# A change to a kernel

A Trainium2 kernel in raw Bass for eight cores. Each change is traced through the code before it is run; then its result is given, and at the end why.

## The inputs

From the reference program:

~~~python
D_MODEL = 1024
BATCH = 8
SEQ = 2048
DEPTH = 4
GRID_W = 64
CTX_LEN = 256
N_MIXERS = 3
Q_BLOCK = 128
ROPE_THETA = 10000.0
EPS = 1e-6
N_MOD = 6
FFN_HIDDEN = -(-(8 * D_MODEL) // (3 * 256)) * 256
CONV_WIDTH = 3
GQA_HEAD_DIM = 128
GQA_HEADS = D_MODEL // GQA_HEAD_DIM
GQA_KV_HEADS = max(GQA_HEADS // 4, 1)
GQA_GROUP = GQA_HEADS // GQA_KV_HEADS
GQA_SCALE = GQA_HEAD_DIM ** -0.5
MLA_HEADS = D_MODEL // 128
MLA_NOPE = 128
MLA_ROPE = 64
MLA_V = 128
MLA_KV_RANK = D_MODEL // 4
MLA_Q_RANK = 3 * MLA_KV_RANK
MLA_SCALE = (MLA_NOPE + MLA_ROPE) ** -0.5
N_A = (DEPTH + 2) // 3
N_B = (DEPTH + 1) // 3
N_C = DEPTH // 3
def setup_inputs(seed: int = 0) -> dict:
    key = jax.random.key(seed)
    ks = iter(jax.random.split(key, 40))
    D = D_MODEL
    f32 = jnp.float32
    def w(shape, fan_in, mult=1.0):
        return jax.random.normal(next(ks), shape, f32) * (mult * fan_in ** -0.5)
    def gain(shape):
        return 1.0 + 0.02 * jax.random.normal(next(ks), shape, f32)
    return {
        'x': jax.random.normal(next(ks), (BATCH, SEQ, D), f32),
        'c': jax.random.normal(next(ks), (BATCH, D), f32),
        'ctx': jax.random.normal(next(ks), (BATCH, CTX_LEN, D), f32),
        'c_ctx': jax.random.normal(next(ks), (D,), f32),
        'ada_w': w((DEPTH, D, N_MOD * D), D, 0.5),
        'ada_b': 0.02 * jax.random.normal(next(ks), (DEPTH, N_MOD * D), f32),
        'norm1_g': gain((DEPTH, D)),
        'norm2_g': gain((DEPTH, D)),
        'ffn_w1': w((DEPTH, D, FFN_HIDDEN), D),
        'ffn_w3': w((DEPTH, D, FFN_HIDDEN), D),
        'ffn_w2': w((DEPTH, FFN_HIDDEN, D), FFN_HIDDEN),
        'conv_w_in': w((N_A, D, 3 * D), D),
        'conv_w': w((N_A, CONV_WIDTH, D), CONV_WIDTH),
        'conv_w_out': w((N_A, D, D), D),
        'gqa_wq': w((N_B, D, GQA_HEADS * GQA_HEAD_DIM), D),
        'gqa_wk': w((N_B, D, GQA_KV_HEADS * GQA_HEAD_DIM), D),
        'gqa_wv': w((N_B, D, GQA_KV_HEADS * GQA_HEAD_DIM), D),
        'gqa_q_norm': gain((N_B, GQA_HEAD_DIM)),
        'gqa_k_norm': gain((N_B, GQA_HEAD_DIM)),
        'gqa_wo': w((N_B, GQA_HEADS * GQA_HEAD_DIM, D), GQA_HEADS * GQA_HEAD_DIM),
        'mla_w_dq': w((N_C, D, MLA_Q_RANK), D),
        'mla_q_norm': gain((N_C, MLA_Q_RANK)),
        'mla_w_uq': w((N_C, MLA_Q_RANK, MLA_HEADS * (MLA_NOPE + MLA_ROPE)), MLA_Q_RANK),
        'mla_w_dkv': w((N_C, D, MLA_KV_RANK + MLA_ROPE), D),
        'mla_kv_norm': gain((N_C, MLA_KV_RANK)),
        'mla_w_ukv': w((N_C, MLA_KV_RANK, MLA_HEADS * (MLA_NOPE + MLA_V)), MLA_KV_RANK),
        'mla_wo': w((N_C, MLA_HEADS * MLA_V, D), MLA_HEADS * MLA_V),
        'final_g': gain((D,)),
    }
~~~

## The kernel

This version passes the check below. Parts that the changes do not touch are left out, as marked.

~~~python
import contextlib
import numpy as np
import ml_dtypes
import concourse.bass as bass
import concourse.mybir as mybir
from concourse.bass_utils import run_bass_kernel_spmd
F32 = mybir.dt.float32
BF16 = mybir.dt.bfloat16
AF = mybir.ActivationFunctionType
ALU = mybir.AluOpType
D = 1024
NT = 2304
NCTX = 256
SEQ = 2048
# ... lines 15 to 17 left out
TCH = [(0, 256), (256, 512), (768, 512), (1280, 512), (1792, 512)]
# ... lines 19 to 27 left out
VOFF = {"c": 0, "cctx": 8, "adab": 16, "n1g": 208, "n2g": 240, "convw": 272, "fing": 320,
# ... lines 29 to 32 left out
def u_at(l, c, n):
    t0 = TCH[n][0]
# ... lines 35 to 40 left out
    for n, (t0, sz) in enumerate(TCH):
# ... lines 42 to 51 left out
    def up(self, event):
        n = self.n
        self.n += 1
        self.where[event] = (n // self.SPAN, n % self.SPAN + 1)
        return (self.sems[n // self.SPAN] if self.sems else None, 1)
    def at(self, event):
        if not self.sems:
            return (None, 0)
        i, v = self.where[event]
        return (self.sems[i], v)
# ... lines 62 to 65 left out
    def wait_ge(self, sem, value):
        if value > 0 and self.met.get(id(sem), 0) < value:
            self.e.wait_ge(sem, value)
            self.met[id(sem)] = value
class Slots:
    def __init__(self, n):
        self.n = n
        self.left = [None] * n
        self.turn = {}
    def take(self, left_by, among=None):
        among = tuple(among) if among is not None else tuple(range(self.n))
        t = self.turn.get(among, 0)
        self.turn[among] = t + 1
        i = among[t % len(among)]
        before = self.left[i]
        self.left[i] = left_by
        return i, before
class Quiet:
    def wait_ge(self, *a, **k):
        return self
    then_inc = matmul = transpose = activation = tensor_tensor = tensor_scalar = wait_ge
    scalar_tensor_tensor = tensor_copy = reciprocal = memset = dma_start = wait_ge
class Plan:
    MAIN = (0, 1, 2, 3, 4, 5)
    FILL = (6, 7)
    def __init__(self):
        self.order = []
        self.loads = []
        self.bank = Slots(8)
        self.tf = Slots(3)
        self.tb = Slots(4)
        self.ob = Slots(2)
        self.pp = Slots(3)
        self.rs = Slots(2)
# ... lines 100 to 107 stand in the diff
        self.norm_begun = set()
        self.norm_done = set()
        self.turned = set()
        self.mod_done = {l: 0 for l in range(DEPTH)}
        self.build()
    def piece(self, kind, **k):
        k["kind"] = kind
        self.order.append(k)
        return k
    def load_w(self, src, rows, cols):
        slot = len(self.loads) % NW
# ... lines 119 to 122 left out
        self.loads.append(w)
        return w
    def ps(self, left_by, among=None):
        return self.bank.take(left_by, among if among is not None else self.MAIN)
    def ps2(self, left_by, firsts):
        b, bf = self.bank.take(left_by, firsts)
# ... lines 129 to 154 stand in the diff
            wt = self.load_w(("ada_w", l, 0, fc * 128), D, 128)
            ev = ("act", "mod", l, fc)
            b, bf = self.ps(ev)
            wt["last"] = ("pe", "mod", l, fc)
            self.piece("mod", l=l, fc=fc, w=wt, b=b, bf=bf)
# ... lines 160 to 171 left out
        key = (l, s, n)
        if key not in self.squared:
# ... lines 174 to 195 left out
        while (l, s, n) not in self.norm_done:
            self.step("out")
    def split(self, l, s, chunks):
        early = [n for n in chunks if (l, s, n) in self.norm_done]
# ... lines 200 to 205 left out
    def ffn(self, l, chunks, then):
        early, late = self.split(l, 1, chunks)
# ... lines 208 to 211 left out
        for gi, grp in enumerate(FGROUPS):
# ... lines 213 to 223 left out
            first = 2 if gi == 0 and early and late else 0
            if first:
                ws = [w13(f) for f in grp[:first]]
                for part in (early, late):
# ... lines 228 to 234 stand in the diff
                    f13(fi, f, *ws, n)
                self.pump(2)
            passes = self.halves(chunks) if gi == 2 else [list(chunks)]
# ... lines 238 to 262 left out
    def conv(self, l, chunks):
        j = l // 3
        early, late = self.split(l, 0, chunks)
# ... lines 266 to 315 left out
        for pi, pchunks in enumerate(self.halves(chunks)):
            for d in range(8):
                wt = self.load_w(("conv_w_out", j, 0, d * 128), D, 128)
                for n in pchunks:
# ... lines 320 to 327 left out
                    if pi == 1:
                        self.pump(1, ("out",))
                if pi == 0:
                    self.pump(1)
            while pending:
# ... lines 333 to 339 stand in the diff
            for n in chunks:
# ... lines 341 to 347 stand in the diff
                    if h > 0:
                        self.complete("next", heads[h]["gen"])
                    if h + 1 < 8:
                        heads[h + 1]["gen"] = self.spawn("next", heads[h + 1]["make"]())
                key = (l, h, n, p)
                it = self.piece("s", l=l, h=h, n=n, p=p, kparts=heads[h]["kparts"], qparts=heads[h]["qparts"],
                                scale=heads[h]["scale"])
                it["b"] = self.ps2(("act", "p") + key, (0, 2))
                it["pp"] = self.pp.take(("pe", "pv") + key)
                done.append(it["pp"][0])
            if i >= KV_LAG:
                h, n, p, pairs = stream[i - KV_LAG]
                if p == 0:
                    ob, obf = self.ps2(("dve", "on", l, h, n), (4,))
                self.piece("pv", l=l, h=h, n=n, p=p, pp=done[i - KV_LAG], v=heads[h]["v"], obf=obf,
                           first=p == 0, last=p == pairs - 1)
                if p == pairs - 1:
                    o = self.ob.take(("pe", "otr", l, h, n))
# ... lines 366 to 385 stand in the diff
        if ("wo", l, h) not in self.pair_w:
            self.pair_w[("wo", l, h)] = [self.load_w((wname, 0, (h - 1 + q) * 128, 0), 128, 1024) for q in range(2)]
        wo = self.pair_w[("wo", l, h)]
        for d in range(8):
# ... lines 390 to 404 stand in the diff
            yield from self.gen_norm(l, 1, n)
    def gen_pnr(self, l, who, wt, gcol, plane, order=(1, 2, 3, 4, 0)):
        slots = {}
# ... lines 408 to 441 stand in the diff
                self.need_norm(l, 0, chunk_of(j * 128))
            it = self.piece("gv", l=l, g=g, j0=j0, nj=nj, w=wt)
            it["b"] = self.ps(("act", "gv", l, g, j0), self.side_banks)
            wt["last"] = ("pe", "gv", l, g, j0)
            yield
    def gqa(self, l, chunks):
        early, late = self.split(l, 0, chunks)
        self.piece("tables", l=l, which=0)
        QP = (10, 11, 12, 13)
        self.pair_w = {}
        self.projected = set()
        def make(h):
            def gen():
                wq = self.load_w(("gqa_wq", 0, 0, h * 128), D, 128)
                yield from self.gen_pnr(l, ("q", h), wq, VOFF["gqn"], QP[h % 4])
            return gen
        heads = {h: {"make": make(h), "kparts": [8 + h // 4], "qparts": [QP[h % 4]], "v": h // 4,
                     "scale": 128.0 ** -0.5} for h in range(8)}
# ... lines 460 to 472 stand in the diff
            wt = self.load_w(("mla_w_uq", 0, 0, h * 192), 768, 128)
            for n in chunks:
                while h >= 3 and ((h - 3) // 2, n) not in self.projected:
                    self.step("out")
                it = self.piece("mk", l=l, h=h, n=n, w=wt, src=tuple(range(8, 14)), plane=self.mla_q(h), what="Q",
# ... lines 478 to 483 left out
            slots = {}
            for i in range(len(cl) + 2):
                if i < len(cl):
                    n = cl[i]
                    key = (l, ("pe", h), n)
                    it = self.piece("mpe", l=l, who=("pe", h), n=n, w=wt, src=tuple(range(8, 14)))
                    it["b"] = self.ps(("act", "mpe") + key, self.side_banks)
# ... lines 491 to 497 stand in the diff
                    yield
        if kv:
            wt = self.load_w(("mla_w_ukv", 0, 0, h * 256), 256, 256)
            for n in ALL5:
                it = self.piece("mk", l=l, h=h, n=n, w=wt, src=(14, 15), plane=par, what="K",
# ... lines 503 to 513 left out
    def mla(self, l, chunks):
        early, late = self.split(l, 0, ALL5)
        self.piece("tables", l=l, which=1)
        self.pair_w = {}
        self.projected = set()
        for which, (wname, cols, base, gcol, parts) in enumerate((
                ("mla_w_dq", 6, 8, VOFF["mqn"], ([n for n in early if n], late)), ("mla_w_dkv", 2, 14, VOFF["mkvn"], (ALL5,)))):
# ... lines 521 to 544 left out
        wt = self.load_w(("mla_w_dkv", 0, 0, 256), D, 64)
# ... lines 546 to 552 left out
        for n in (1, 2, 3, 4):
            it = [x for x in self.order[-5 - n:] if x["kind"] == "mpe" and x["n"] == n][0]
            self.rope_piece(l, "kpe", n, 64, it["qn"][0], 6, ("act", "mpe", l, "kpe", n), 2)
        for plane in (6, 4, 5):
            self.piece("zero", l=l, plane=plane)
        def make(h):
            return lambda: self.gen_mla_head(l, h, chunks, True, True)
        heads = {h: {"make": make(h), "kparts": [h % 2, 6], "qparts": [self.mla_q(h), 4 + h % 2], "v": h % 2,
# ... lines 561 to 567 stand in the diff
        yield
        for t in range(4):
            for half in range(2):
                it = self.piece("fx", n=n, t=t, half=half)
# ... lines 572 to 575 left out
    def build(self):
# ... lines 577 to 586 left out
        for l in range(DEPTH):
            kind = l % 3
            chunks = ALL5 if l < 2 else lat
# ... lines 590 to 599 left out
def _rope_tables():
    rows = np.repeat(np.arange(SEQ // 64, dtype=np.float32), 64)
# ... lines 602 to 634 left out
class Program:
# ... lines 636 to 667 left out
    def up(self, *event):
        return self.tally[event[0]].up(event)
    def at(self, event):
        if event is None:
            return (None, 0)
        return self.tally[event[0]].at(event)
    def pl(self, i, n):
        t0, sz = TCH[n]
        return self.PL[:, i, t0:t0 + sz]
# ... lines 677 to 682 left out
    def vt(self, i):
        return self.VT[:, i:i + 1]
    def sp_program(self, e):
        w = Waiter(e)
        e.dma_start(out=self.ident[:], in_=self.ident_d).then_inc(self.s_const, 16)
        e.dma_start(out=self.CB[:], in_=self.cb_d).then_inc(self.s_const, 16)
        for it in self.plan.order:
# ... lines 690 to 698 left out
                e.dma_start(out=self.XST[:, j % 4, :], in_=src).then_inc(self.s_x[j % 4], 16)
            elif k == "tables":
                l, base = it["l"], 2 * it["which"]
# ... lines 702 to 708 stand in the diff
                n, t, half = it["n"], it["t"], it["half"]
                slot = it["o"][0]
                w.wait_ge(*self.at(("act" if half == 0 else "dve", "fo", n, half, t)))
                r0 = TCH[n][0] - NCTX + t * 128
# ... lines 713 to 715 left out
        for slot in sorted(self.out_n):
# ... lines 717 to 724 left out
    def pool_program(self, e):
        w = Waiter(e)
        for ld in self.plan.loads:
            name, i, r0, c0 = ld["src"]
# ... lines 729 to 732 left out
    def pe_program(self, e):
# ... lines 734 to 736 left out
        def weights(ld):
            w.wait_ge(self.s_w[ld["slot"]], ld["val"])
            return self.wv(ld)
        for it in self.plan.order:
# ... lines 741 to 757 left out
            elif k == "mod":
# ... lines 759 to 764 left out
                m.then_inc(*self.up("pe", "mod", l, fc))
            elif k == "nss":
# ... lines 767 to 770 left out
                for c in range(8):
                    w.wait_ge(*self.at(it["sq"][c]))
                    m = e.matmul(self.PS[b][:, 0:sz], ones, self.pl(h_base(l, s) + c, n), start=c == 0, stop=c == 7)
                m.then_inc(*self.up("pe", "ss", l, s, n))
            elif k == "fss":
                n = it["n"]
                t0 = TCH[n][0]
# ... lines 778 to 839 left out
            elif k == "proj":
# ... lines 841 to 850 left out
                m.then_inc(*self.up("pe", "po", l, part, d, n))
# ... lines 852 to 861 left out
            elif k == "pnr2":
                l, who, n = it["l"], it["who"], it["n"]
                sz = TCH[n][1]
                b, bf = it["b"]
# ... lines 866 to 871 stand in the diff
                b, bf = it["b"]
                w.wait_ge(*self.at(it["ready"]))
                w.wait_ge(*self.at(bf))
                e.matmul(self.PS[b][0:rows, 0:sz], self.CB[0:rows, it["rm"], 0:rows], self.TB[it["src"]][0:rows, 0:sz],
                         start=True, stop=True).then_inc(*self.up("pe", "rot", l, who, n))
# ... lines 877 to 888 left out
            elif k == "s":
# ... lines 890 to 894 left out
                else:
                    w.wait_ge(*self.at(("act", "mk", l, h, "Q", n)))
                    w.wait_ge(*self.at(("dve", "rope", l, ("pe", h), n)))
# ... lines 898 to 901 left out
                for t in range(2):
# ... lines 903 to 906 left out
                    else:
                        w.wait_ge(*self.at(("act", "mk", l, h, "K", tn)))
                        w.wait_ge(*self.at(("dve", "rope", l, "kpe", tn) if tn else ("act", "mpe", l, "kpe", 0)))
# ... lines 910 to 991 left out
    def act_program(self, e):
        w = Waiter(e)
        for it in self.plan.order:
# ... lines 995 to 1011 left out
            elif k == "sq":
                l, s, n, c = it["l"], it["s"], it["n"], it["c"]
                if it["eng"] == "act":
                    for ev in self.x_ready(l, s, n, c):
                        w.wait_ge(*self.at(ev))
                    t0, sz = TCH[n]
                    e.activation(self.pl(h_base(l, s) + c, n), self.XT[:, c, t0:t0 + sz], AF.Square).then_inc(*self.up("act", "sq", l, s, n, c))
            elif k == "nr":
# ... lines 1020 to 1024 left out
                e.activation(b, b, AF.Ln, scale=1.0 / D, bias=self.epsT[:, 0:1]).then_inc(*self.up("act", "ln", l, s, n))
                w.wait_ge(*self.at(("act", "ln", l, s, n)))
                e.activation(b, b, AF.Exp, scale=-0.5).then_inc(*self.up("act", "r", l, s, n))
            elif k == "nap":
# ... lines 1029 to 1031 left out
                w.wait_ge(*self.at(("act", "mod", l, (3 * s) * 8 + 7)))
                w.wait_ge(*self.at(("dve", "mp", l, s)))
                for q in range(2):
                    c = it["c"] + q
                    w.wait_ge(*self.at(("dve", "hm", l, s, n, c)))
                    e.activation(self.pl(h_base(l, s) + c, n), self.TF[it["tm"][q][0]][:, 0:sz], AF.Identity,
                                 scale=self.MOD[:, l, (3 * s + 1) * 8 + c, j:j + 1], bias=self.MOD[:, l, 3 * s * 8 + c, j:j + 1]).then_inc(*self.up("act", "h", l, s, n, c))
            elif k == "fss":
# ... lines 1040 to 1042 left out
                e.activation(b, b, AF.Ln, scale=1.0 / D, bias=self.epsT[:, 0:1]).then_inc(*self.up("act", "rln", n))
                w.wait_ge(*self.at(("act", "rln", n)))
                e.activation(self.RST[:, n - 1, :], b, AF.Exp, scale=-0.5).then_inc(*self.up("act", "rstd", n))
            elif k == "fx":
                n, t, half = it["n"], it["t"], it["half"]
                if half == 0:
                    slot, sf = it["o"]
                    w.wait_ge(*self.at_out(sf))
                    w.wait_ge(*self.at(("act", "rstd", n)))
                    w.wait_ge(*self.at(("pe", "fx", n, t, half)))
                    e.activation(self.FO[:, slot, :], self.PS[it["b"][0]][:, :], AF.Copy, scale=self.RST[:, n - 1, t:t + 1]).then_inc(*self.up("act", "fo", n, half, t))
            elif k == "f13":
                l, f, n = it["l"], it["f"], it["n"]
                sz = TCH[n][1]
                slot, sf = it["s1"]
                w.wait_ge(*self.at(sf))
                w.wait_ge(*self.at(("pe", "p1", l, f, n)))
                e.activation(self.TF[slot][:, 0:sz], self.PS[it["p1"][0]][:, 0:sz], AF.Silu).then_inc(*self.up("act", "s1", l, f, n))
            elif k == "cu":
                l, c, n = it["l"], it["c"], it["n"]
                sz = TCH[n][1]
                slot, sf = it["xs"]
                w.wait_ge(*self.at(sf))
                w.wait_ge(*self.at(("pe", "px", l, c, n)))
                e.activation(self.TF[slot][:, 0:sz], self.PS[it["px"][0]][:, 0:sz], AF.Copy).then_inc(*self.up("act", "xs", l, c, n))
            elif k == "cz":
# ... lines 1069 to 1071 left out
                slot, sf = it["a0"]
                w.wait_ge(*self.at(sf))
                w.wait_ge(*self.at(("dve", "pad", l)))
                w.wait_ge(*self.at(("dve", "u", l, c, n)))
                e.activation(self.TF[slot][:, 0:sz], self.FP[:, o - 1:o - 1 + sz], AF.Copy,
                             scale=self.vt(VOFF["convw"] + (l // 3) * 24 + c)).then_inc(*self.up("act", "a0", l, c, n))
            elif k == "pnr1":
                l, who, n = it["l"], it["who"], it["n"]
                sz = TCH[n][1]
                slot, sf = it["sq"]
# ... lines 1082 to 1096 stand in the diff
                e.activation(self.VX[:, g, j0:j0 + nj, 0:128], self.PS[it["b"][0]][:, 0:nj * 128].rearrange("p (t d) -> p t d", d=128),
                             AF.Copy).then_inc(*self.up("act", "gv", l, g, j0))
            elif k == "s":
# ... lines 1100 to 1102 left out
                slot, sf = it["pp"]
                w.wait_ge(*self.at(sf))
                w.wait_ge(*self.at(("pe", "s", l, h, n, p)))
                e.activation(self.PP[slot][:, :, 0:sz], self.PSA[:, b:b + 2, 0:sz], AF.Exp, scale=it["scale"]).then_inc(*self.up("act", "p", l, h, n, p))
            elif k == "mk":
# ... lines 1108 to 1110 left out
                e.activation(self.pl(it["plane"], n), self.PS[it["b"][0]][:, 0:sz], AF.Copy).then_inc(*self.up("act", "mk", l, h, it["what"], n))
            elif k == "mpe":
# ... lines 1113 to 1115 left out
                if n == 0:
                    e.activation(self.PL[0:64, 6, 0:sz], self.PS[it["b"][0]][0:64, 0:sz], AF.Copy).then_inc(*self.up("act", "mpe", l, who, n))
                    continue
                slot, sf = it["qn"]
                w.wait_ge(*self.at(sf))
                e.activation(self.TB[slot][0:64, 0:sz], self.PS[it["b"][0]][0:64, 0:sz], AF.Copy).then_inc(*self.up("act", "mpe", l, who, n))
            elif k == "lat":
# ... lines 1123 to 1125 left out
                slot, sf = it["sq"]
                w.wait_ge(*self.at(sf))
                w.wait_ge(*self.at(("pe", "latp", l, which, c, n)))
                e.activation(self.TB[slot][:, 0:sz], self.PS[b][:, 0:sz], AF.Square).then_inc(*self.up("act", "latq", l, which, c, n))
                e.activation(self.pl(it["plane"], n), self.PS[b][:, 0:sz], AF.Copy, scale=self.vt(it["gcol"])).then_inc(*self.up("act", "latc", l, which, c, n))
# ... lines 1131 to 1135 left out
    def act_rstd(self, e, w, b, summed, lnt, out, outf, nfeat, sz, evln, evr):
        slot, sf = lnt
        w.wait_ge(*self.at(("dve", "eps")))
        w.wait_ge(*self.at(sf))
        w.wait_ge(*self.at(summed))
        e.activation(self.TF[slot][:, 0:sz], self.PS[b][:, 0:sz], AF.Ln, scale=1.0 / nfeat, bias=self.epsT[:, 0:1]).then_inc(*self.up(*evln))
        w.wait_ge(*self.at(evln))
# ... lines 1143 to 1149 stand in the diff
            return [("dve", "xin", j), ("act", "xin", j)]
        if s == 0:
            return [("dve", "f2", l - 1, 2, c, n)]
        return [("dve", "po", l, {0: 0, 1: 3, 2: 3}[l % 3], c, n)]
    def dve_program(self, e):
        w = Waiter(e)
        e.memset(self.epsT[:], EPS).then_inc(*self.up("dve", "eps"))
        e.memset(self.VX[:, :, :, 128:129], 1.0).then_inc(*self.up("dve", "ones"))
        for it in self.plan.order:
# ... lines 1159 to 1168 left out
            elif k == "modp":
                l, sub = it["l"], it["sub"]
                v = 1 if sub == 0 else 4
                w.wait_ge(*self.at(("act", "mod", l, v * 8 + 7)))
# ... lines 1173 to 1178 left out
            elif k == "sq":
                l, s, n, c = it["l"], it["s"], it["n"], it["c"]
                if it["eng"] == "dve":
                    for ev in self.x_ready(l, s, n, c):
                        w.wait_ge(*self.at(ev))
                    t0, sz = TCH[n]
                    xa = self.XT[:, c, t0:t0 + sz]
                    e.tensor_tensor(self.pl(h_base(l, s) + c, n), xa, xa, ALU.mult).then_inc(*self.up("dve", "sq", l, s, n, c))
            elif k == "nap":
                l, s, n = it["l"], it["s"], it["n"]
                t0, sz = TCH[n]
                w.wait_ge(*self.at(("act", "r", l, s, n)))
                for q in range(2):
                    c = it["c"] + q
                    slot, sf = it["tm"][q]
                    w.wait_ge(*self.at(sf))
                    e.tensor_tensor(self.TF[slot][:, 0:sz], self.XT[:, c, t0:t0 + sz], self.PS[it["ss"][0]][:, 0:sz], ALU.mult).then_inc(*self.up("dve", "hm", l, s, n, c))
# ... lines 1196 to 1202 left out
            elif k == "fx":
                n, t, half = it["n"], it["t"], it["half"]
                if half == 1:
                    slot, sf = it["o"]
                    w.wait_ge(*self.at_out(sf))
                    w.wait_ge(*self.at(("act", "rstd", n)))
                    w.wait_ge(*self.at(("pe", "fx", n, t, half)))
                    e.tensor_scalar(self.FO[:, slot, :], self.PS[it["b"][0]][:, :], self.RST[:, n - 1, t:t + 1], None, ALU.mult).then_inc(*self.up("dve", "fo", n, half, t))
            elif k == "f13":
# ... lines 1212 to 1215 left out
                e.tensor_tensor(self.pl(8 - h_base(l, 1) + it["fi"], n), self.TF[it["s1"][0]][:, 0:sz], self.PS[it["p3"][0]][:, 0:sz], ALU.mult).then_inc(*self.up("dve", "g", l, f, n))
            elif k == "f2":
                l, gi, d, n = it["l"], it["gi"], it["d"], it["n"]
                t0, sz = TCH[n]
                w.wait_ge(*self.at(("pe", "f2", l, gi, d, n)))
                w.wait_ge(*self.at(("act", "mod", l, 40 + d)))
# ... lines 1222 to 1224 left out
                e.scalar_tensor_tensor(xa, self.PS[it["b"][0]][:, 0:sz], self.mod_gate(l, 1, d, n), xa, ALU.mult, ALU.add).then_inc(*self.up("dve", "f2", l, gi, d, n))
            elif k == "proj":
                l, part, d, n = it["l"], it["part"], it["d"], it["n"]
                t0, sz = TCH[n]
                w.wait_ge(*self.at(("pe", "po", l, part, d, n)))
                w.wait_ge(*self.at(("act", "mod", l, 16 + d)))
                if part > 0:
                    w.wait_ge(*self.at(("dve", "po", l, part - 1, d, n)))
                xa = self.XT[:, d, t0:t0 + sz]
                e.scalar_tensor_tensor(xa, self.PS[it["b"][0]][:, 0:sz], self.mod_gate(l, 0, d, n), xa, ALU.mult, ALU.add).then_inc(*self.up("dve", "po", l, part, d, n))
            elif k == "cpad":
# ... lines 1236 to 1238 left out
                else:
                    w.wait_ge(*self.at(("dve", "rope", 2, ("pe", 7), 4)))
                for i, col in enumerate((0, 257, 258, 2307) if l == 0 else (0, 2049, 2052, 4101)):
                    e.memset(self.FP[:, col:col + 1], 0.0).then_inc(*self.up("dve", "pad%d" % i if i < 3 else "pad", l))
            elif k == "cu":
# ... lines 1244 to 1253 left out
                e.tensor_tensor(self.FP[:, o:o + sz], self.PS[it["pc"][0]][:, 0:sz], self.TF[it["xs"][0]][:, 0:sz], ALU.mult).then_inc(*self.up("dve", "u", l, c, n))
            elif k == "cz":
# ... lines 1256 to 1263 left out
                e.scalar_tensor_tensor(self.TF[a1][:, 0:sz], self.FP[:, o:o + sz], self.vt(wc + 8), self.TF[a0][:, 0:sz],
                                       ALU.mult, ALU.add).then_inc(*self.up("dve", "a1", l, c, n))
                w.wait_ge(*self.at(it["a2"][1]))
                w.wait_ge(*self.at(("dve", "a1", l, c, n)))
                e.scalar_tensor_tensor(self.TF[a2][:, 0:sz], self.FP[:, o + 1:o + 1 + sz], self.vt(wc + 16), self.TF[a1][:, 0:sz],
                                       ALU.mult, ALU.add).then_inc(*self.up("dve", "a2", l, c, n))
# ... lines 1270 to 1304 stand in the diff
                slot, sf = it["o"]
                rc = self.RCP[:, slot, 0:nq, :]
                w.wait_ge(*self.at(("pe", "pv", l, h, n, 8 if n else 0)))
                e.reciprocal(rc, self.OPS[:, 0:nq, 128:129]).then_inc(*self.up("dve", "rc", l, h, n))
                w.wait_ge(*self.at(sf))
                w.wait_ge(*self.at(("dve", "rc", l, h, n)))
                e.tensor_tensor(self.OB[slot][:, 0:nq, :], self.OPS[:, 0:nq, 0:128], rc.to_broadcast([128, nq, 128]), ALU.mult).then_inc(*self.up("dve", "on", l, h, n))
            elif k == "otr":
# ... lines 1313 to 1315 left out
                e.tensor_copy(self.pl(it["plane"], n), self.PS[it["b"][0]][:, 0:sz]).then_inc(*self.up("dve", "ot", l, h, n))
# ... lines 1317 to 1320 left out
            elif k == "latr":
# ... lines 1322 to 1324 left out
                for c in range(it["cols"]):
                    pa = self.pl(it["base"] + c, n)
                    e.tensor_tensor(pa, pa, self.RS[it["rs"][0]][:, 0:sz], ALU.mult).then_inc(*self.up("dve", "lat", l, which, c, n))
            elif k == "zero":
                l, plane = it["l"], it["plane"]
                w.wait_ge(*self.at(("pe", "rot", l, "kpe", 4)))
                e.memset(self.PL[64:128, plane, :], 0.0).then_inc(*self.up("dve", "zero", l, plane))
    def build(self):
        nc = self.nc
        with contextlib.ExitStack() as st:
# ... lines 1335 to 1339 left out
            self.PL = sb("PL", [128, NPL, NT], BF16)
            FPT = sb("FP", [128, UW], F32)
            self.FP = FPT[:, :]
            self.TAB = FPT[:, 0:2 * SEQ].rearrange("p (u t) -> p u t", t=SEQ)
            self.XST = FPT[:, 0:2 * SEQ].rearrange("p (s t) -> p s t", t=1024)
            self.FO = FPT[:, 1024:4096].rearrange("p (s t) -> p s t", t=512)
            self.VX = sb("VX", [128, 2, 18, VP], BF16)
            self.WR = [sb("WR%d" % i, [128, 1024], BF16) for i in range(NW)]
            self.TF = [sb("TF%d" % i, [128, 512], F32) for i in range(3)]
            self.TB = [sb("TB%d" % i, [128, 512], BF16) for i in range(4)]
            self.OB = [sb("OB%d" % i, [128, 4, 128], BF16) for i in range(2)]
            self.PP = [sb("PP%d" % i, [128, 2, 512], BF16) for i in range(3)]
            self.RS = [sb("RS%d" % i, [128, 512], F32) for i in range(2)]
# ... lines 1353 to 1356 left out
            self.CB = sb("CB", [128, 4, 128], BF16)
# ... lines 1358 to 1360 left out
            self.epsT = sb("epsT", [128, 1], F32)
# ... lines 1362 to 1368 left out
            self.s_rope = sem("rope_in")
# ... lines 1370 to 1387 left out
        n, at = {}, {}
        for it in self.plan.order:
# ... lines 1390 to 1400 left out
def make_in_maps(inputs, cores):
    ident, cb, rope = _host_consts()
# ... lines 1403 to 1443 left out
~~~

## The check

Each version is built for the chip and then run in the instruction-level simulator with its race detector on. The run must end, and the outputs must be finite and agree with the reference within bounds. A version can fail by a data race, a semaphore race, a deadlock, NaN or inf, wrong values, a read of memory that it has not written, or a refusal by the build. The simulator fills memory that was never written with NaN and refuses most reads of bytes that still belong to an earlier tile.

## Change 1, to the kernel above

~~~diff
--- before.py
+++ after.py
@@ -100,8 +100,9 @@
         self.fo = Slots(6)
         self.w_last = [None] * NW
         self.w_count = [0] * NW
-        self.side = {"next": [], "val": [], "out": [], "mod": []}
+        self.side = {"next": [], "alt": [], "val": [], "out": [], "mod": []}
         self.turn = 0
+        self.clock = 0
         self.side_banks = self.MAIN
         self.squared = set()
         self.sq_by = {}
@@ -129,26 +130,31 @@
         bf2 = self.bank.left[b + 1]
         self.bank.left[b + 1] = left_by
         return b, (bf, bf2)
-    def spawn(self, line, gen):
-        self.side[line].append(gen)
+    def spawn(self, line, gen, delay=0):
+        self.side[line].append([gen, self.clock + delay])
         return gen
-    def step(self, line):
+    def step(self, line, early=True):
         q = self.side[line]
         while q:
+            if not early and q[0][1] > self.clock:
+                return False
             try:
-                next(q[0])
+                q[0][1] = self.clock + (next(q[0][0]) or 0)
                 return True
             except StopIteration:
                 q.pop(0)
         return False
-    def pump(self, k=1, lines=("next", "val", "out", "mod")):
-        for _ in range(k):
+    def pump(self, k=1, lines=("next", "val", "out", "mod"), early=True):
+        for got in range(k):
             for i in range(len(lines)):
                 self.turn += 1
-                if self.step(lines[self.turn % len(lines)]):
+                if self.step(lines[self.turn % len(lines)], early):
                     break
+            else:
+                return got
+        return k
     def complete(self, line, gen=None):
-        while self.side[line] and (gen is None or gen in self.side[line]):
+        while self.side[line] and (gen is None or gen in [x[0] for x in self.side[line]]):
             self.step(line)
     def gen_mod(self, l):
         for fc in range(48):
@@ -228,7 +234,7 @@
                     for fi in range(first):
                         for n in part:
                             f13(fi, grp[fi], *ws[fi], n)
-                            self.pump(2, ("out",))
+                            self.pump(3, ("out",))
             for fi, f in list(enumerate(grp))[first:]:
                 ws = w13(f)
                 for n in chunks:
@@ -333,7 +339,7 @@
                 self.square(*pending.pop(0))
             if pi == 0:
                 self.spawn_norms(l, 1, pchunks)
-    def attn(self, l, chunks, heads):
+    def attn(self, l, chunks, heads, rate):
         self.side_banks = self.FILL
         stream = []
         for h in range(8):
@@ -341,7 +347,9 @@
                 pairs = 1 if n == 0 else 9
                 stream += [(h, n, p, pairs) for p in range(pairs)]
         done = []
+        due = 0.0
         for i in range(len(stream) + KV_LAG):
+            self.clock += 1
             if i < len(stream):
                 h, n, p, pairs = stream[i]
                 if p == 0 and n == chunks[0]:
@@ -366,20 +374,19 @@
                     while o[1] is not None and o[1] not in self.turned:
                         self.step("out")
                     self.piece("ofin", l=l, h=h, n=n, o=o)
-                    self.spawn("out", self.gen_out(l, h, n, o[0], heads))
-            self.pump(1 + i % 2)
-        self.begin_norm1(l, chunks)
+                    self.spawn("out", self.gen_out(l, h, n, o[0], heads), 3)
+                    if h == 7:
+                        self.norm_begun.add((l, 1, n))
+            due = min(due + rate, 3.0)
+            due -= self.pump(int(due), ("next", "out"), False)
+        self.complete("next")
         self.side_banks = self.MAIN
-    def begin_norm1(self, l, chunks):
-        while any(((7 // 2, n) not in self.projected) for n in chunks):
-            self.step("out")
     def gen_out(self, l, h, n, oslot, heads):
         plane = heads[h]["qparts"][0]
-        yield
         it = self.piece("otr", l=l, h=h, n=n, o=oslot, plane=plane)
-        it["b"] = self.ps(("dve", "ot", l, h, n), self.side_banks)
+        it["b"] = self.ps(("dve", "ot", l, h, n), self.FILL)
         self.turned.add(("pe", "otr", l, h, n))
-        yield
+        yield 2
         if h % 2 == 0:
             return
         wname = "gqa_wo" if l == 1 else "mla_wo"
@@ -390,15 +397,13 @@
             key = (l, h // 2, d, n)
             it = self.piece("proj", l=l, part=h // 2, d=d, n=n, planes=[heads[h - 1]["qparts"][0], plane],
                             ws=[(wo[q], 0, d * 128) for q in range(2)], ready=("dve", "ot", l, h, n))
-            it["b"] = self.ps(("dve", "po") + key, self.side_banks)
+            it["b"] = self.ps(("dve", "po") + key, self.FILL)
             for q in range(2):
                 wo[q]["last"] = ("pe", "po") + key
             if h == 7 and d:
                 self.square(l, 1, n, d - 1, "dve" if d - 1 in DVE_SQ else "act")
             if d == 7:
                 self.projected.add((h // 2, n))
-                if h == 7:
-                    self.norm_begun.add((l, 1, n))
             yield
         if h == 7:
             self.square(l, 1, n, 7, "act")
@@ -408,34 +413,39 @@
         def s1(n):
             self.need_norm(l, 0, n)
             key = (l, who, n)
-            it = self.piece("pnr1", l=l, who=who, n=n, w=wt)
-            it["b"] = self.ps(("dve", "qr") + key, self.side_banks)
+            it = self.piece("pnr1", l=l, who=who, n=n, w=wt, gcol=gcol)
+            it["b"] = self.ps(("act", "qg") + key, self.side_banks)
             it["sq"] = self.tb.take(("pe", "qss") + key)
-            it["qr"] = self.tb.take(("dve", "rope" if n else "qn") + key)
+            it["qg"] = self.tb.take(("dve", "ra") + key)
             slots[n] = it
             wt["last"] = ("pe", "qp") + key
         def s2(n):
             key = (l, who, n)
-            it = self.piece("pnr2", l=l, who=who, n=n, sq=slots[n]["sq"], qr=slots[n]["qr"], gcol=gcol, plane=plane)
-            it["b"] = self.ps(("act", "qrs") + key, self.side_banks)
+            it = self.piece("pnr2", l=l, who=who, n=n, sq=slots[n]["sq"], qg=slots[n]["qg"])
+            it["b"] = self.ps(("act", "qln") + key, self.side_banks)
+            if n:
+                it["rot"] = self.ps(("dve", "rb") + key, self.side_banks)
+                it["tb"] = self.tf.take(("dve", "rc") + key)
+            it["ta"] = self.tf.take(("dve", "qn") + key)
             it["rs"] = self.rs.take(("dve", "qn") + key)
+            slots[n] = it
         def s3(n):
-            if n:
-                self.rope_piece(l, who, n, 128, slots[n]["qr"][0], plane, ("dve", "qn", l, who, n), 1)
+            self.piece("pnr3", l=l, who=who, n=n, plane=plane, ta=slots[n]["ta"][0], rs=slots[n]["rs"][0])
         for i in range(len(order) + 1):
             if i < len(order):
                 s1(order[i])
-                yield
+                yield 2
             if i:
-                s2(order[i - 1])
-                yield
                 s3(order[i - 1])
-                yield
+            if i < len(order):
+                s2(order[i])
+            yield 1
     def rope_piece(self, l, who, n, rows, src, plane, ready, rm):
         key = (l, who, n)
         it = self.piece("rope", l=l, who=who, n=n, rows=rows, src=src, plane=plane, ready=ready, rm=rm)
-        it["b"] = self.ps(("dve", "rope") + key, self.side_banks)
+        it["b"] = self.ps(("dve", "rb") + key, self.side_banks)
         it["ta"] = self.tf.take(("dve", "rope") + key)
+        it["tb"] = self.tf.take(("dve", "rope") + key)
     def gen_gv(self, l, g, wt, groups):
         for j0, nj in groups:
             for j in (j0, j0 + nj - 1):
@@ -460,13 +470,14 @@
         wk0, wv0, wq0, wk1, wv1 = [self.load_w(x, D, 128) for x in (
             ("gqa_wk", 0, 0, 0), ("gqa_wv", 0, 0, 0), ("gqa_wq", 0, 0, 0), ("gqa_wk", 0, 0, 128), ("gqa_wv", 0, 0, 128))]
         for order, groups in (((1, 2, 0), GVG[:3]), ((3, 4), GVG[3:])):
-            for who, wt, g, plane in ((("k", 0), wk0, "gkn", 8), (("q", 0), wq0, "gqn", QP[0]), (("k", 1), wk1, "gkn", 9)):
-                self.spawn("next", self.gen_pnr(l, who, wt, VOFF[g], plane, order))
+            for line, who, wt, g, plane in (("next", ("k", 0), wk0, "gkn", 8), ("alt", ("q", 0), wq0, "gqn", QP[0]),
+                                            ("next", ("k", 1), wk1, "gkn", 9)):
+                self.spawn(line, self.gen_pnr(l, who, wt, VOFF[g], plane, order))
             for g, wt in ((0, wv0), (1, wv1)):
                 self.spawn("val", self.gen_gv(l, g, wt, groups))
-            while self.side["next"] or self.side["val"]:
-                self.pump(1, ("next", "out", "val"))
-        self.attn(l, chunks, heads)
+            while self.side["next"] or self.side["alt"] or self.side["val"]:
+                self.pump(1, ("next", "out", "alt", "val"))
+        self.attn(l, chunks, heads, 1.0)
     def gen_mla_head(self, l, h, chunks, kv, q):
         par = h % 2
         if q:
@@ -491,7 +502,7 @@
                     it["qn"] = self.tb.take(("dve", "rope") + key)
                     slots[n] = it["qn"][0]
                     wt["last"] = ("pe", "mpe") + key
-                    yield
+                    yield 1
                 if i >= 2:
                     n = cl[i - 2]
                     self.rope_piece(l, ("pe", h), n, 64, slots[n], 4 + par, ("act", "mpe", l, ("pe", h), n), 2)
@@ -561,7 +572,7 @@
                      "scale": 192.0 ** -0.5} for h in range(8)}
         self.spawn("next", heads[0]["make"]())
         self.complete("next")
-        self.attn(l, chunks, heads)
+        self.attn(l, chunks, heads, 1.34)
     def gen_final(self, n):
         ss = self.ps(("act", "rstd", n), self.FILL)
         self.piece("fss", n=n, ss=ss)
@@ -702,7 +713,7 @@
                 w.wait_ge(*self.at(("dve", "z", 0, 7, 4)))
                 w.wait_ge(*self.at(("act", "a0", 0, 7, 4)))
                 if it["which"] == 1:
-                    w.wait_ge(*self.at(("dve", "rope", 1, ("q", 7), 4)))
+                    w.wait_ge(*self.at(("dve", "rc", 1, ("q", 7), 4)))
                 for u in range(2):
                     e.dma_start(out=self.TAB[:, u, :], in_=self.rope_d[base + u]).then_inc(self.s_rope, 16)
             elif k == "fx":
@@ -866,6 +877,11 @@
                 w.wait_ge(*self.at(("act", "qsq", l, who, n)))
                 w.wait_ge(*self.at(bf))
                 e.matmul(self.PS[b][:, 0:sz], ones, self.TB[it["sq"][0]][:, 0:sz], start=True, stop=True).then_inc(*self.up("pe", "qss", l, who, n))
+                if n:
+                    r, rf = it["rot"]
+                    w.wait_ge(*self.at(("act", "qg", l, who, n)))
+                    w.wait_ge(*self.at(rf))
+                    e.matmul(self.PS[r][:, 0:sz], self.CB[:, 1, :], self.TB[it["qg"][0]][:, 0:sz], start=True, stop=True).then_inc(*self.up("pe", "rot", l, who, n))
             elif k == "rope":
                 l, who, n, rows = it["l"], it["who"], it["n"], it["rows"]
                 sz = TCH[n][1]
@@ -1082,15 +1098,19 @@
                 w.wait_ge(*self.at(sf))
                 w.wait_ge(*self.at(("pe", "qp", l, who, n)))
                 e.activation(self.TB[slot][:, 0:sz], self.PS[it["b"][0]][:, 0:sz], AF.Square).then_inc(*self.up("act", "qsq", l, who, n))
+                slot, sf = it["qg"]
+                w.wait_ge(*self.at(sf))
+                e.activation(self.TB[slot][:, 0:sz], self.PS[it["b"][0]][:, 0:sz], AF.Copy, scale=self.vt(it["gcol"])).then_inc(*self.up("act", "qg", l, who, n))
             elif k == "pnr2":
                 l, who, n = it["l"], it["who"], it["n"]
                 sz = TCH[n][1]
-                b = self.PS[it["b"][0]][:, 0:sz]
+                slot, sf = it["rs"]
+                rs = self.RS[slot][:, 0:sz]
+                w.wait_ge(*self.at(sf))
                 w.wait_ge(*self.at(("pe", "qss", l, who, n)))
-                e.activation(b, b, AF.Ln, scale=1.0 / 128, bias=self.epsT[:, 0:1]).then_inc(*self.up("act", "qln", l, who, n))
+                e.activation(rs, self.PS[it["b"][0]][:, 0:sz], AF.Ln, scale=1.0 / 128, bias=self.epsT[:, 0:1]).then_inc(*self.up("act", "qln", l, who, n))
                 w.wait_ge(*self.at(("act", "qln", l, who, n)))
-                w.wait_ge(*self.at(it["rs"][1]))
-                e.activation(self.RS[it["rs"][0]][:, 0:sz], b, AF.Exp, scale=-0.5).then_inc(*self.up("act", "qrs", l, who, n))
+                e.activation(rs, rs, AF.Exp, scale=-0.5).then_inc(*self.up("act", "qrs", l, who, n))
             elif k == "gv":
                 l, g, j0, nj = it["l"], it["g"], it["j0"], it["nj"]
                 w.wait_ge(*self.at(("pe", "gv", l, g, j0)))
@@ -1143,7 +1163,7 @@
         w.wait_ge(*self.at(outf))
         e.activation(out[:, 0:sz], self.TF[slot][:, 0:sz], AF.Exp, scale=-0.5).then_inc(*self.up(*evr))
     def qk_ready(self, l, who, n):
-        return ("dve", "rope", l, who, n) if n else ("dve", "qn", l, who, n)
+        return ("dve", "qn", l, who, n)
     def x_ready(self, l, s, n, c):
         if s == 0 and l == 0:
             j = (TCH[n][0] + TCH[n][1]) // 128 - 1
@@ -1270,35 +1290,46 @@
                 w.wait_ge(*self.at(("pe", "pb", l, c, n)))
                 w.wait_ge(*self.at(("dve", "a2", l, c, n)))
                 e.tensor_tensor(self.pl(8 - h_base(l, 0) + c, n), self.TF[a2][:, 0:sz], self.PS[it["pb"][0]][:, 0:sz], ALU.mult).then_inc(*self.up("dve", "z", l, c, n))
-            elif k == "pnr1":
-                l, who, n = it["l"], it["who"], it["n"]
-                sz = TCH[n][1]
-                slot, sf = it["qr"]
-                w.wait_ge(*self.at(sf))
-                w.wait_ge(*self.at(("act", "qsq", l, who, n)))
-                e.tensor_copy(self.TB[slot][:, 0:sz], self.PS[it["b"][0]][:, 0:sz]).then_inc(*self.up("dve", "qr", l, who, n))
             elif k == "pnr2":
                 l, who, n = it["l"], it["who"], it["n"]
-                sz = TCH[n][1]
-                q = self.TB[it["qr"][0]][:, 0:sz]
+                t0, sz = TCH[n]
+                c0 = t0 - NCTX
+                ta, taf = it["ta"]
+                q = self.TB[it["qg"][0]][:, 0:sz]
+                w.wait_ge(*self.at(("act", "qg", l, who, n)))
+                w.wait_ge(*self.at(taf))
+                if n == 0:
+                    e.tensor_copy(self.TF[ta][:, 0:sz], q).then_inc(*self.up("dve", "ra", l, who, n))
+                    continue
+                w.wait_ge(self.s_rope, 32)
+                e.tensor_tensor(self.TF[ta][:, 0:sz], q, self.TAB[:, 0, c0:c0 + sz], ALU.mult).then_inc(*self.up("dve", "ra", l, who, n))
+                tb, tbf = it["tb"]
+                w.wait_ge(*self.at(tbf))
+                w.wait_ge(*self.at(("pe", "rot", l, who, n)))
+                e.tensor_tensor(self.TF[tb][:, 0:sz], self.PS[it["rot"][0]][:, 0:sz], self.TAB[:, 1, c0:c0 + sz], ALU.mult).then_inc(*self.up("dve", "rb", l, who, n))
+                w.wait_ge(*self.at(("dve", "rb", l, who, n)))
+                e.tensor_tensor(self.TF[ta][:, 0:sz], self.TF[ta][:, 0:sz], self.TF[tb][:, 0:sz], ALU.add).then_inc(*self.up("dve", "rc", l, who, n))
+            elif k == "pnr3":
+                l, who, n = it["l"], it["who"], it["n"]
+                sz = TCH[n][1]
                 w.wait_ge(*self.at(("act", "qrs", l, who, n)))
-                w.wait_ge(*self.at(("dve", "qr", l, who, n)))
-                out = q if n else self.pl(it["plane"], 0)
-                e.scalar_tensor_tensor(out, q, self.vt(it["gcol"]), self.RS[it["rs"][0]][:, 0:sz], ALU.mult, ALU.mult).then_inc(*self.up("dve", "qn", l, who, n))
+                w.wait_ge(*self.at(("dve", "rc" if n else "ra", l, who, n)))
+                e.tensor_tensor(self.pl(it["plane"], n), self.TF[it["ta"]][:, 0:sz], self.RS[it["rs"]][:, 0:sz], ALU.mult).then_inc(*self.up("dve", "qn", l, who, n))
             elif k == "rope":
                 l, who, n, rows = it["l"], it["who"], it["n"], it["rows"]
                 t0, sz = TCH[n]
                 c0 = t0 - NCTX
                 ta, taf = it["ta"]
-                rp = self.PS[it["b"][0]][0:rows, 0:sz]
-                w.wait_ge(self.s_rope, 32 if l == 1 else 64)
+                tb, tbf = it["tb"]
+                w.wait_ge(self.s_rope, 64)
                 w.wait_ge(*self.at(it["ready"]))
                 w.wait_ge(*self.at(taf))
                 e.tensor_tensor(self.TF[ta][0:rows, 0:sz], self.TB[it["src"]][0:rows, 0:sz], self.TAB[0:rows, 0, c0:c0 + sz], ALU.mult).then_inc(*self.up("dve", "ra", l, who, n))
+                w.wait_ge(*self.at(tbf))
                 w.wait_ge(*self.at(("pe", "rot", l, who, n)))
-                e.tensor_tensor(rp, rp, self.TAB[0:rows, 1, c0:c0 + sz], ALU.mult).then_inc(*self.up("dve", "rb", l, who, n))
+                e.tensor_tensor(self.TF[tb][0:rows, 0:sz], self.PS[it["b"][0]][0:rows, 0:sz], self.TAB[0:rows, 1, c0:c0 + sz], ALU.mult).then_inc(*self.up("dve", "rb", l, who, n))
                 w.wait_ge(*self.at(("dve", "rb", l, who, n)))
-                e.tensor_tensor(self.PL[0:rows, it["plane"], t0:t0 + sz], self.TF[ta][0:rows, 0:sz], rp, ALU.add).then_inc(*self.up("dve", "rope", l, who, n))
+                e.tensor_tensor(self.PL[0:rows, it["plane"], t0:t0 + sz], self.TF[ta][0:rows, 0:sz], self.TF[tb][0:rows, 0:sz], ALU.add).then_inc(*self.up("dve", "rope", l, who, n))
             elif k == "ofin":
                 l, h, n = it["l"], it["h"], it["n"]
                 nq = TCH[n][1] // 128
~~~

### Trace

**Step 1. Hunks in order.**
- `Plan.__init__`: a line "alt" and a `clock`.
- `spawn/step/pump/complete`: entries become `[gen, time]`; `early` chooses whether delays count.
- `ffn`: `pump(3, ("out",))`.
- `attn`: a rate, delays, `norm_begun` set earlier; `begin_norm1` removed.
- `gen_out`: `otr` and `proj` banks come from FILL (6, 7).
- `gen_pnr`: `pnr1` gains TB slot "qg"; `pnr2` gains bank "rot" and TF slots "tb" and "ta"; new piece `pnr3`.
- `rope_piece`: a second TF slot; the bank is released at "rb".
- `gqa`: q0 goes on line "alt"; `mla`: rate 1.34 and `yield 1`.
- SP: the table reload waits on "rc". PE: a rot matmul in `pnr2`. ACT: the gain copy; Ln and Exp through RS. DVE: new `pnr2` and `pnr3`, and `rope` with TF[tb].

**Step 2. Queue functions.** `q[0][1] = self.clock + (next(q[0][0]) or 0)` takes a bare `yield` as 0. `complete` compares against `[x[0] for x in ...]`, and `spawn` still returns the generator. `step` defaults to `early=True`, so prologue and `need_norm` calls ignore delays. `pump` returns a count, which `due -=` uses. These close on their own lines.

**Step 3. Does an ACT write to TB[qg] overtake PE's rot read?** The slot is released by `("dve", "ra")`, while PE also reads it. With two streams in the prologue, k0 takes TB 0 (sq) and 1 (qg), and q0 takes 2 and 3. k0's next `pnr1` retakes 0 and 1 after its own `pnr2` stands in the order. PE therefore issues rot for the first chunk before qp for the later one. ACT waits on `("pe", "qp", l, who, n)` before it writes either slot. The Trainium skill's TensorE page states that matmuls start and complete in program order, so that wait covers the rot read. Closed, with no help from the release event.

**Step 4. Operands.** `tensor_tensor` into TF reads one PSUM bank and one SBUF plane; the PSUM page allows one PSUM input on VectorE. The gain copy reads PSUM and writes bf16 to SBUF. Exp over RS in place waits on "qln". The add over TF[ta] waits on "rb", which counts after "ra" on the same engine; the old rope had the same shape of wait, and this is left as a small doubt. The rotation of the gained but unnormalised q commutes with the per-token rstd, since `ones` sums over all partitions; the values agree. n = 0 copies q to TF and `pnr3` scales it. Correct.

**Step 5. RS slots.** There are two. k0 takes 0 and q0 takes 1; each generator emits `s3(order[i - 1])` before `s2(order[i])`, so a retake of RS 0 waits on a "qn" already in the order. Closed for two streams.

**Step 6. TF slots with the two streams alone.** `self.tf = Slots(3)`. For n > 0, `pnr2` takes "tb" (left by "rc", in the same piece) and then "ta" (left by "qn", in the later piece `pnr3`). k0 chunk 1: tb = 0, ta = 1. q0 chunk 1: tb = 2, ta = 0, after "rc" of k0, which stands earlier. k0 emits `pnr3`, then chunk 2: tb = 1 (left by a "qn" just emitted), ta = 2. q0 emits `pnr3`, then tb = 0, ta = 1. The rotation fits exactly two streams with nothing else taking TF.

**Step 7. Does anything else take TF between `pnr2` and `pnr3`?** The normalisation piece does: DVE's `nap` has `slot, sf = it["tm"][q]` for two q, waits `w.wait_ge(*self.at(sf))`, and writes `self.TF[slot]`. The take itself is in a left-out line, but the buffer is TF, which has only three slots and one `Slots(3)`.

Norm generators run on "out": `need_norm` loops `self.step("out")` until `norm_done`. The prologue pumps `("next", "out", "alt", "val")`, so "out" gets a turn between "next" and "alt" whenever it holds something. Also `s1(n)` calls `need_norm` itself, and `s1(order[1])` runs after `s2(order[0])` and before `s3(order[0])`.

**Step 8. Run that by hand.** Let the TF counter be at 0.
- Turn "next": k0 `s2(1)`, tb = 0 and ta = 1; slot 1 is now left by `("dve", "qn", l, ("k", 0), 1)`.
- Turn "out": one `nap`, slots 2 and 0; slot 0 is left by "rc" of k0, already ahead.
- Turn "alt": q0 `s2(1)`, tb = 1. Its `tbf` is "qn" of k0 chunk 1.
- Only two turns of "next" later does k0 emit `s3(1)`, the piece that increments that event.

DVE runs the pieces in plan order. In q0's `pnr2` it meets `w.wait_ge(*self.at(tbf))` for an increment made by a DVE instruction behind it in the same queue. That wait can never be met.

With the nap one turn later, after q0's `s2` (tb = 2, ta = 0), the counter stands at 1: `nap` takes slot 1, again left by the unissued "qn", and DVE stops in `nap`. With k1 alone, tb = 0 and ta = 1, naps take 2, 0, and then 1 before `s3` if two fall in the gap. Four naps drained by `need_norm` inside `s1` cover all three slots, so that path fails too.

**Step 9. Is a norm still pending when the prologue starts?** The scheduling lines at the end of `ffn` are left out. What is printed points to it: `ffn` splits its last group by `self.halves(chunks)`, `conv` spawns the norms of its first half, and `gqa` orders chunks (1, 2, 0) before (3, 4), calls `split` for early and late, and includes "out" in its pump. A norm of layer 1 needs the last `f2` of its chunk (`x_ready`), so chunks of the second half can hardly be normalised before `gqa` begins. Their naps then fall into the first phase. The old `pnr2` held no TF slot over a yield: its rope took "ta" and freed it in one piece.

**Step 10. Remaining places, briefly.** `rope_piece` takes two TF slots, both left by "rope" of the same piece, so no hold spans a yield. In attention the "next" line alone takes TF; gen_out's norms begin only at h = 7, when no next head exists. FILL banks: `s1` takes one, `s2` both, all freed inside their own pieces. The SP wait on "rc" for q7 chunk 4 follows the last table read of layer 1 in DVE's order. `qk_ready` names "qn", which `pnr3` raises for every n.

**Step 11. Weighing.** The one serious finding is the TF slot held from `pnr2` to `pnr3` while naps on "out" rotate through the same three slots: DVE would wait on its own later instruction. It is fixed by the plan's order and so independent of timing, given a pending norm. The TB release event is the weaker concern and closes through qp. The forecast is a deadlock in layer 1's prologue; the remaining doubt is the left-out norm and ffn scheduling.

Verdict before the run: it deadlocks (chance of passing: 20 in 100).

### Result

The version deadlocked.

~~~text
DeadlockException: Deadlock detected!
simulate(): machine quiescent with 5 timeline(s) still parked — deadlock:
  Core 0: DVE waits for an instruction of its own.
  Core 0: DVE is stuck at I-34248 (EventSemaphore, just before kernel.py:1309): dve_done0 (Sem124) is 590 and must be >= 595. DVE I-34250 (TensorTensor, kernel.py:1309) would add 1, but comes 2 instructions after this wait, on the same engine; 1875 more instructions would add to it.
  Core 0: PE is stuck at I-6047 (EventSemaphore, just before kernel.py:884): dve_done0 (Sem124) is 590 and must be >= 591. DVE I-34250 (TensorTensor, kernel.py:1309) would add 1, but comes 2 instructions after I-34248, where DVE is stuck; 1875 more instructions would add to it.
  Core 0: PL is stuck at I-38950 (EventSemaphore, just before kernel.py:743): pe_done0 (Sem121) is 661 and must be >= 691. PE I-6048 (Matmult, kernel.py:884) would add 1, but comes 1 instruction after I-6047, where PE is stuck; 2338 more instructions would add to it.
  Core 0: ACT is stuck at I-28255 (EventSemaphore, just before kernel.py:1053): dve_done0 (Sem124) is 590 and must be >= 593. DVE I-34250 (TensorTensor, kernel.py:1309) would add 1, but comes 2 instructions after I-34248, where DVE is stuck; 1875 more instructions would add to it.
  Core 0: SP is stuck at I-39801 (EventSemaphore, just before kernel.py:718): dve_done0 (Sem124) is 590 and must be >= 984. DVE I-34250 (TensorTensor, kernel.py:1309) would add 1, but comes 2 instructions after I-34248, where DVE is stuck; 1875 more instructions would add to it.
~~~

## Trying a fix

Steps 7 and 8 found it. DVE stops at `tbf` in `pnr2` (line 1309), needing 595 at 590. Its own "rb" and "rc" make 591 and 592, likely one `nap` 593 and 594 (ACT waits for 593), `pnr3`'s "qn" 595. Ending the TF hold at "rc" needs no new SBUF.

~~~diff
--- before.py
+++ after.py
@@ -422,14 +422,14 @@
         def s2(n):
             key = (l, who, n)
-            it = self.piece("pnr2", l=l, who=who, n=n, sq=slots[n]["sq"], qg=slots[n]["qg"])
+            it = self.piece("pnr2", l=l, who=who, n=n, sq=slots[n]["sq"], qg=slots[n]["qg"], plane=plane)
             it["b"] = self.ps(("act", "qln") + key, self.side_banks)
             if n:
                 it["rot"] = self.ps(("dve", "rb") + key, self.side_banks)
                 it["tb"] = self.tf.take(("dve", "rc") + key)
-            it["ta"] = self.tf.take(("dve", "qn") + key)
+                it["ta"] = self.tf.take(("dve", "rc") + key)
             it["rs"] = self.rs.take(("dve", "qn") + key)
             slots[n] = it
         def s3(n):
-            self.piece("pnr3", l=l, who=who, n=n, plane=plane, ta=slots[n]["ta"][0], rs=slots[n]["rs"][0])
+            self.piece("pnr3", l=l, who=who, n=n, plane=plane, rs=slots[n]["rs"][0])
         for i in range(len(order) + 1):
             if i < len(order):
@@ -1295,11 +1295,11 @@
                 t0, sz = TCH[n]
                 c0 = t0 - NCTX
-                ta, taf = it["ta"]
                 q = self.TB[it["qg"][0]][:, 0:sz]
                 w.wait_ge(*self.at(("act", "qg", l, who, n)))
+                if n == 0:
+                    e.tensor_copy(self.pl(it["plane"], n), q).then_inc(*self.up("dve", "ra", l, who, n))
+                    continue
+                ta, taf = it["ta"]
                 w.wait_ge(*self.at(taf))
-                if n == 0:
-                    e.tensor_copy(self.TF[ta][:, 0:sz], q).then_inc(*self.up("dve", "ra", l, who, n))
-                    continue
                 w.wait_ge(self.s_rope, 32)
                 e.tensor_tensor(self.TF[ta][:, 0:sz], q, self.TAB[:, 0, c0:c0 + sz], ALU.mult).then_inc(*self.up("dve", "ra", l, who, n))
@@ -1309,5 +1309,5 @@
                 e.tensor_tensor(self.TF[tb][:, 0:sz], self.PS[it["rot"][0]][:, 0:sz], self.TAB[:, 1, c0:c0 + sz], ALU.mult).then_inc(*self.up("dve", "rb", l, who, n))
                 w.wait_ge(*self.at(("dve", "rb", l, who, n)))
-                e.tensor_tensor(self.TF[ta][:, 0:sz], self.TF[ta][:, 0:sz], self.TF[tb][:, 0:sz], ALU.add).then_inc(*self.up("dve", "rc", l, who, n))
+                e.tensor_tensor(self.pl(it["plane"], n), self.TF[ta][:, 0:sz], self.TF[tb][:, 0:sz], ALU.add).then_inc(*self.up("dve", "rc", l, who, n))
             elif k == "pnr3":
                 l, who, n = it["l"], it["who"], it["n"]
@@ -1315,5 +1315,6 @@
                 w.wait_ge(*self.at(("act", "qrs", l, who, n)))
                 w.wait_ge(*self.at(("dve", "rc" if n else "ra", l, who, n)))
-                e.tensor_tensor(self.pl(it["plane"], n), self.TF[it["ta"]][:, 0:sz], self.RS[it["rs"]][:, 0:sz], ALU.mult).then_inc(*self.up("dve", "qn", l, who, n))
+                pa = self.pl(it["plane"], n)
+                e.tensor_tensor(pa, pa, self.RS[it["rs"]][:, 0:sz], ALU.mult).then_inc(*self.up("dve", "qn", l, who, n))
             elif k == "rope":
                 l, who, n, rows = it["l"], it["who"], it["n"], it["rows"]
~~~

The rotated value now goes to its destination plane and `pnr3` scales it there, so both TF slots are released inside `pnr2` and no `nap` can inherit an unissued "qn". Readers of the plane still wait for "qn". The new costs are one more bf16 rounding and an earlier plane write, which for n > 0 waits on "rot", later on PE than "qss". A plane or bank hazard in left-out scheduling, hidden by the deadlock, is the main doubt. Chance of passing: 77 in 100.

The patched version passed the check.

The run confirms that with both TF slots freed at "rc" the plan ends and the values agree, the extra bf16 rounding included; the patched version was not run on a chip. It cures the fault and keeps the two streams and the later `pnr3`. It gives up the fp32 scratch held until the rstd scaling. That one `nap` supplies 593 and 594 was a guess over left-out lines, marked likely. No hunk was tested alone.

## Why change 1 failed

The rule that decides the case is in the code and the message: an engine must not wait for an increment made by a later instruction of its own queue. Before the change the old `pnr2` took no TF slot, and the old rope took and freed its slot within one piece. A chip would hang too: the skill's PSUM page makes the VectorE queue strict FIFO.

The trace in hindsight. Step 8 decided it, and its first hand run fits the message. Steps 6 and 8 hold.

Step 9 was a guess over left-out `ffn` lines, and step 7 rested on a left-out take of `tm`. ACT parked just before the norm's `AF.Identity` activation supports that norms were pending; that they took TF slots is likely, since DVE writes them to `self.TF[slot]`. The small doubt in step 4, a wait on "rb" alone before the add, also stands in the patched version: the simulator accepts it, a chip was not tried.

To carry over. When a change makes a buffer slot stay held from one planned piece to a later one, rotate the slot counter by hand with every other user of that pool interleaved, and check that no engine waits for a release that stands later in its own queue.
